# A change to a kernel

A Trainium2 kernel in Tile for eight cores. Each change is traced through the code before it is run; then its result is given, and at the end why.

## The inputs

From the reference program:

~~~python
D_MODEL = 1024
BATCH = 1
SEQ = 1024
DEPTH = 1
DEC_BATCH = 1
DEC_SEQ = 1024
PAST_LEN = 128
N_META = 16
GRID_W = 64
HEAD_DIM = 64
N_Q_HEADS = 8
N_KV_HEADS = 2
ATTN_WIDTH = N_Q_HEADS * HEAD_DIM
KV_WIDTH = N_KV_HEADS * HEAD_DIM
LRU_WIDTH = D_MODEL - ATTN_WIDTH
LRU_BLOCKS = 8
LRU_BLOCK_W = LRU_WIDTH // LRU_BLOCKS
IN_WIDTH = ATTN_WIDTH + 2 * KV_WIDTH + 2 * LRU_WIDTH
CONV_W = 4
CONV_LEFT = 2
LRU_C = 8.0
ROPE_AXIS_DIM = HEAD_DIM // 2
ROPE_THETA = 10000.0
Q_BLOCK = 128
FFN_HIDDEN = -(-8 * D_MODEL // (3 * 256)) * 256
EPS = 1e-6
kernel_name = "hymba_griffin_axial_gqa_encoder"
_drawn_inputs = setup_float32
def setup_float32(seed: int = 0) -> dict:
    key = jax.random.key(0)
    ks = jax.random.split(key, 24)
    f32 = jnp.float32
    nrm = lambda k, shape, scale: scale * jax.random.normal(k, shape, f32)
    gain = lambda k, shape: 1.0 + 0.02 * jax.random.normal(k, shape, f32)
    u = jax.random.uniform(ks[14], (DEPTH, 2, LRU_WIDTH), f32, minval=0.9, maxval=0.999)
    s = u ** (1.0 / LRU_C)
    lru_lam = jnp.log(s) - jnp.log1p(-s)
    return {
        "x_prompt": jax.random.normal(ks[0], (BATCH, SEQ, D_MODEL), f32),
        "x_sample": jax.random.normal(ks[1], (DEC_BATCH, DEC_SEQ, D_MODEL), f32),
        "meta_tokens": nrm(ks[2], (N_META, D_MODEL), 1.0),
        "norm_mix_g": gain(ks[3], (DEPTH, D_MODEL)),
        "w_in": nrm(ks[4], (DEPTH, D_MODEL, IN_WIDTH), D_MODEL ** -0.5),
        "q_norm_g": gain(ks[5], (DEPTH, HEAD_DIM)),
        "k_norm_g": gain(ks[6], (DEPTH, HEAD_DIM)),
        "conv_w": nrm(ks[7], (DEPTH, CONV_W, LRU_WIDTH), CONV_W ** -0.5),
        "conv_b": nrm(ks[8], (DEPTH, LRU_WIDTH), 0.01),
        "lru_w_a": nrm(ks[9], (DEPTH, 2, LRU_BLOCKS, LRU_BLOCK_W, LRU_BLOCK_W), LRU_BLOCK_W ** -0.5),
        "lru_b_a": nrm(ks[10], (DEPTH, 2, LRU_WIDTH), 0.01),
        "lru_w_x": nrm(ks[11], (DEPTH, 2, LRU_BLOCKS, LRU_BLOCK_W, LRU_BLOCK_W), LRU_BLOCK_W ** -0.5),
        "lru_b_x": nrm(ks[12], (DEPTH, 2, LRU_WIDTH), 0.01),
        "lru_lam": lru_lam,
        "attn_out_g": gain(ks[15], (DEPTH, ATTN_WIDTH)),
        "lru_out_g": gain(ks[16], (DEPTH, LRU_WIDTH)),
        "w_out": nrm(ks[17], (DEPTH, D_MODEL, D_MODEL), D_MODEL ** -0.5),
        "norm_ffn_g": gain(ks[18], (DEPTH, D_MODEL)),
        "w_gate_up": nrm(ks[19], (DEPTH, D_MODEL, 2 * FFN_HIDDEN), D_MODEL ** -0.5),
        "w_down": nrm(ks[20], (DEPTH, FFN_HIDDEN, D_MODEL), FFN_HIDDEN ** -0.5),
        "final_norm_g": gain(ks[21], (D_MODEL,)),
    }
def setup_float32(seed=0):
    import zlib
    import numpy as np
    out = dict(_drawn_inputs(seed))
    spreads = {}
    factors = {'q_norm_g': 4.66,
     'k_norm_g': 4.675,
     'lru_b_a': 21.95,
     'lru_b_x': 8.0,
     'attn_out_g': 14.993,
     'lru_out_g': 15.025,
     'norm_ffn_g': 5.18,
     'final_norm_g': 7.489}
    for name, (base, spread) in spreads.items():
        noise = np.random.default_rng([zlib.crc32(name.encode()), seed]).standard_normal(out[name].shape)
        drawn = base * np.exp(spread * noise) if base else spread * noise
        out[name] = __import__('jax').numpy.asarray(drawn.astype(out[name].dtype))
    for name, factor in factors.items():
        out[name] = (out[name] * factor).astype(out[name].dtype)
    return out
def setup_inputs():
    return {k: jnp.asarray(v).astype(jnp.bfloat16) for k, v in setup_float32(0).items()}
~~~

## The kernel

This version passes the check below. Parts that the changes do not touch are left out, as marked.

~~~python
import numpy as np
import concourse.bass as bass
from concourse import mybir
F32 = mybir.dt.float32
BF = mybir.dt.bfloat16
ACT = mybir.ActivationFunctionType
ALU = mybir.AluOpType
AX = mybir.AxisListType
EPS = 1e-6
D = 1024
NE = 24
TT = 256 + NE
GROUPS = [list(range(8))]
NW = 20
DEPTH = 3
KVW = 772
NRES = 7
def input_shard_spec():
    return {}
def _core_table():
# ... lines 21 to 30 left out
    is0 = (core == 0).astype(np.float32)[:, None]
# ... lines 32 to 34 left out
    return np.ascontiguousarray(np.concatenate([c, s, is0, 1 - is0, 1 - is7, is7, onef, oneb], 1).astype(np.float32))
def kernel(tc, ins, outs):
    nc = tc.nc
    V, S, G, T, SY = nc.vector, nc.scalar, nc.gpsimd, nc.tensor, nc.sync
# ... lines 39 to 45 left out
    xs = [ins["x_prompt"], ins["x_sample"]]
    import contextlib
    es = contextlib.ExitStack()
    with es:
        cst = es.enter_context(tc.sbuf_pool(name="cst", bufs=1))
        wp = es.enter_context(tc.sbuf_pool(name="wp", bufs=1))
        keep = es.enter_context(tc.sbuf_pool(name="keep", bufs=1))
        pp = es.enter_context(tc.psum_pool(name="pp", bufs=1))
        def ps(tag, shape, dt=F32, name="ps"):
            return pp.tile(shape, dt, name=name, tag=tag, bufs={"A": 2, "B": 2, "M": 1, "O": 1, "F": 2}[tag])
        x_sb = keep.tile([128, 3, D], BF, name="x_sb")
# ... lines 57 to 63 stand in the diff
        for s in range(2):
            SY.dma_start(out=x_sb[:, s, :], in_=xs[s][0, bass.ds(base, 128), :])
        S.dma_start(out=x_sb[0:16, 2, :], in_=ins["meta_tokens"][:, :])
        G.dma_start(out=x_sb[16:17, 2, :], in_=xs[0][0, 0:1, :])
        G.dma_start(out=x_sb[17:18, 2, :], in_=xs[1][0, 0:1, :])
# ... lines 69 to 80 stand in the diff
                dep(i, wring[-1 - DEPTH])
            return t
        def dep(i, j):
            tc.add_manual_dep(i.ins, j.ins.name, mybir.DependencyInfo(mybir.DependencyClass.Sync, mybir.DependencyReason.DATA), reason="order")
# ... lines 85 to 119 stand in the diff
        onesf = cst.tile([128, 128], F32, name="onesf")
        V.memset(onesf[:], 1.0)
        onesb = cst.tile([128, 1], BF, name="onesb")
        V.memset(onesb[:], 1.0)
        mhalf = cst.tile([128, 8], F32, name="mhalf")
        V.memset(mhalf[:], -0.5)
        rx = cst.tile([128, 3], F32, name="rx")
        ssx = cst.tile([128, 3], F32, name="ssx")
        V.memset(ssx[:], 1024.0)
# ... lines 129 to 134 stand in the diff
        V_m = keep.tile([16, 2, 65], BF, name="V_m")
        G.memset(kv_mine[:, 512:KVW], 1.0)
        G.memset(V_m[:], 1.0)
        wks = contextlib.ExitStack()
        wk = wks.enter_context(tc.sbuf_pool(name="wk", bufs=1))
# ... lines 140 to 148 stand in the diff
        for s in range(3):
            n = 128 if s < 2 else NE
            pt = ps("A", [128, 8, 128], BF, name="xtp")
            for k in range(8):
                T.transpose(pt[:, k, 0:n], x_sb[0:n, s, k * 128:(k + 1) * 128], idb[0:n, 0:n])
            if s == 1:
                for k in range(8):
                    S.activation(out=xT[:, k, 128:256], in_=pt[:, k, :], func=ACT.Copy, scale=gmix[:, k:k + 1])
            else:
                V.tensor_tensor(out=xT[:, :, s * 128:s * 128 + n], in0=pt[:, :, 0:n],
                                in1=gmix[:].unsqueeze(2).to_broadcast([128, 8, n]), op=ALU.mult)
        junk = wk.tile([128, D], BF, name="junk", tag="junk", bufs=1)
# ... lines 161 to 167 stand in the diff
            n = 128 if s < 2 else NE
            pk = ps("B", [128, 256], name="pk")
            for k in range(8):
                T.matmul(pk[0:n, :], lhsT=xT[:, k, s * 128:s * 128 + n], rhs=win[2][:, k, :], start=(k == 0), stop=(k == 7))
            V.tensor_scalar(out=kraw[0:n, s, :, :], in0=pk[0:n, 0:128].rearrange("p (v d) -> p v d", v=2), scalar1=rx[0:n, s:s + 1], scalar2=None, op0=ALU.mult)
            m = 128 if s < 2 else 16
            vdst = kv_mine[:, 512 + s * 130:642 + s * 130].rearrange("p (v d) -> p v d", v=2)[:, :, 0:64] if s < 2 else V_m[:, :, 0:64]
            S.activation(out=vdst, in_=pk[0:m, 128:256].rearrange("p (v d) -> p v d", v=2), func=ACT.Copy, scale=rx[0:m, s:s + 1])
        def swapped(ap, h):
            return ap.rearrange("p (x h i) -> p x h i", h=2, i=16)[:, :, h, :]
        CK = cst.tile([128, 3, 2, 64], F32, name="CK")
        SK = cst.tile([128, 3, 2, 64], F32, name="SK")
        CQ = cst.tile([128, 64], F32, name="CQ")
        SQ = cst.tile([128, 64], F32, name="SQ")
        G.memset(SK[:], 0.0)
        for g, C_, S_ in ((gk, CK[:, 0, 0, :], SK[:, 0, 0, :]), (gq, CQ[:], SQ[:])):
            V.tensor_tensor(out=C_, in0=tab[:, 0:64], in1=g[:], op=ALU.mult)
            for h in range(2):
                V.tensor_tensor(out=swapped(S_, h), in0=swapped(tab[:, 64:128], h), in1=swapped(g[:], 1 - h), op=ALU.mult)
        for s, v in ((0, 1), (1, 0), (1, 1)):
            G.tensor_copy(out=CK[:, s, v, :], in_=CK[:, 0, 0, :])
            G.tensor_copy(out=SK[:, s, v, :], in_=SK[:, 0, 0, :])
        for v in range(2):
            G.tensor_copy(out=CK[:, 2, v, :], in_=gk[:])
        kf = kraw[:].rearrange("p s v d -> p (s v d)")
        k6 = kf.rearrange("p (a d) -> p a d", d=64)
        ksq = wk.tile([128, 384], F32, name="ksq", tag="qs", bufs=4)
# ... lines 195 to 201 stand in the diff
        for h in range(2):
            V.tensor_tensor(out=swapped(kt2[:], h), in0=swapped(kf, 1 - h), in1=swapped(SK[:].rearrange("p s v d -> p (s v d)"), h), op=ALU.mult)
        V.tensor_tensor(out=kt1[:], in0=kt1[:], in1=kt2[:], op=ALU.add)
        V.tensor_tensor(out=krot[:, :, 0:64], in0=kt1[:].rearrange("p (a d) -> p a d", d=64),
                        in1=kss[:].unsqueeze(2).to_broadcast([128, 6, 64]), op=ALU.mult)
        V.tensor_copy(out=krot[:, :, 65:128], in_=krot[:, :, 0:63])
        pkt = ps("M", [128, 4, 128], BF, name="pkt")
        for a in range(4):
            T.transpose(pkt[:, a, :], krot[:, a, :], idb[:])
        V.tensor_copy(out=kv_mine[:, 0:512], in_=pkt[:].rearrange("p a t -> p (a t)"))
        pkm = ps("M", [128, 2, 16], BF, name="pkm")
        for a in range(2):
            T.transpose(pkm[:, a, :], krot[0:16, 4 + a, :], idb[0:16, 0:16])
        V.tensor_copy(out=kT_m[:], in_=pkm[:])
        with tc.collective(replica_groups=GROUPS, shared_outs=[kv_all[:]], sems=1) as cc:
            i0 = cc.remote_dma_broadcast_einops(kv_all[:], kv_mine[:], remote_sem=cc.sems[0], repeat="R p f -> S p R f")
            cc.wait_inc(cc.sems[0], i0, acquire=[kv_all[:]])
# ... lines 219 to 275 stand in the diff
            pq = ps("F", [128, 512], name="pq")
            for k in range(8):
                for c in range(2):
                    T.matmul(pq[:, c * 256:(c + 1) * 256], lhsT=xT[:, k, s * 128:(s + 1) * 128], rhs=win[c][:, k, :], start=(k == 0 and c == 0), stop=(k == 7), skip_group_check=True)
            t1 = wk.tile([128, 8, 64], F32, name="qt1_%d" % s, tag="qs", bufs=4)
            t2 = wk.tile([128, 8, 64], F32, name="qt2_%d" % s, tag="qs", bufs=4)
            qn = wk.tile([128, 8, 64], F32, name="qn%d" % s, tag="qs", bufs=4)
            qrot = wk.tile([128, 8, 128], BF, name="qrot%d" % s, tag="qrot")
            qss = wk.tile([128, 8], F32, name="qss%d" % s)
            G.memset(qrot[:, :, 64:65], 0.0)
            p8 = pq[:].rearrange("p (h d) -> p h d", h=8)
            S.activation(out=t1[:], in_=p8, func=ACT.Square, scale=rx[:, s:s + 1])
            V.tensor_reduce(out=qss[:], in_=t1[:], axis=AX.X, op=ALU.add)
            rsqrt(qss[:], qss[:], 1.0 / 64, 8)
            V.tensor_scalar(out=qss[:], in0=qss[:], scalar1=rx[:, s:s + 1], scalar2=None, op0=ALU.mult)
            V.tensor_tensor(out=qn[:], in0=p8, in1=qss[:].unsqueeze(2).to_broadcast([128, 8, 64]), op=ALU.mult)
            q4 = qn[:].rearrange("p h (a e i) -> p h a e i", a=2, e=2)
            t4 = t2[:].rearrange("p h (a e i) -> p h a e i", a=2, e=2)
            s4 = SQ[:].rearrange("p (a e i) -> p a e i", a=2, e=2)
            for h in range(2):
                E.tensor_tensor(out=t4[:, :, :, h, :], in0=q4[:, :, :, 1 - h, :], in1=s4[:, :, h, :].unsqueeze(1).to_broadcast([128, 8, 2, 16]), op=ALU.mult)
            E.tensor_tensor(out=t1[:], in0=qn[:], in1=CQ[:].unsqueeze(1).to_broadcast([128, 8, 64]), op=ALU.mult)
            E.tensor_tensor(out=t1[:], in0=t1[:], in1=t2[:], op=ALU.add)
            E.tensor_copy(out=qrot[:, :, 0:64], in_=t1[:])
            E.tensor_tensor(out=qrot[:, :, 65:128], in0=t1[:, :, 0:63], in1=qrot[:, :, 0:63], op=ALU.subtract)
            pqt = ps("M", [128, 8, 128], BF, name="pqt")
            for h in range(8):
# ... lines 303 to 350 stand in the diff
            sumt = X["sumt"]
            a_f = wk.tile([128, 4, 147], F32, name="a_f%d" % s)
            a_b = wk.tile([128, 4, 129], F32, name="a_b%d" % s)
            u_f = wk.tile([128, 4, 147], BF, name="u_f%d" % s)
            u_b = wk.tile([128, 4, 129], BF, name="u_b%d" % s)
            pay = wk.tile([128, 16], F32, name="pay%d" % s)
# ... lines 357 to 363 stand in the diff
            for d in range(2):
# ... lines 365 to 375 stand in the diff
            G.memset(a_f[:, :, 0:1], 0.0)
            G.memset(a_f[:, :, 18:19], 0.0)
            G.memset(a_b[:, :, 128:129], 0.0)
            G.memset(u_f[:, :, 18:19], 0.0)
            G.memset(u_b[:, :, 128:129], 0.0)
            h_f = wk.tile([128, 4, 147], F32, name="h_f", tag="hf", bufs=2)
            h_b = wk.tile([128, 4, 129], F32, name="h_b", tag="hb", bufs=2)
            V.tensor_tensor_scan(flat(h_f), flat(a_f), flat(u_f), 0.0, ALU.mult, ALU.add)
            V.tensor_tensor_scan(flat(h_b)[:, ::-1], flat(a_b)[:, ::-1], flat(u_b)[:, ::-1], 0.0, ALU.mult, ALU.add)
            V.tensor_copy(out=pay[:, 8:12], in_=h_f[:, :, 146])
# ... lines 386 to 388 left out
            G.memset(ta[:], 0.0)
            G.memset(tu[:], 0.0)
            V.tensor_copy(out=tu[:, 0, :, 0], in_=h_f[:, :, 15])
            recv = keep.tile([128, 8, 16], F32, name="recv%d" % s)
            with tc.collective(replica_groups=GROUPS, shared_outs=[recv[:]], sems=1) as cc:
                i0 = cc.remote_dma_broadcast_einops(recv[:], pay[:], remote_sem=cc.sems[0], repeat="R p f -> S p R f")
                cc.wait_inc(cc.sems[0], i0, acquire=[recv[:]])
            X.update(a=(a_f, a_b), u=(u_f, u_b), ta=ta, tu=tu, recv=recv)
        yg = keep.tile([128, 2, 4, 128], BF, name="yg")
        def lru_fold(s):
            X = L[s]
            ta, tu = X["ta"], X["tu"]
            u_f, u_b = X["u"]
            a_f, a_b = X["a"]
            tf = wk.tile([128, 2, 4, 9], F32, name="tf%d" % s)
            rv = X["recv"][:].rearrange("p r (w d c) -> p r w d c", w=2, d=2)
            for d in range(2):
                for w, dst in ((0, ta), (1, tu)):
                    src = rv[:, :, w, d, :] if d == 0 else rv[:, ::-1, w, d, :]
                    V.tensor_copy(out=dst[:, d, :, 1:9], in_=src.rearrange("p r c -> p c r"))
            V.tensor_tensor_scan(tf[:].rearrange("p d c j -> p (d c j)"), ta[:].rearrange("p d c j -> p (d c j)"), tu[:].rearrange("p d c j -> p (d c j)"), 0.0, ALU.mult, ALU.add)
            sel = wk.tile([128, 2, 4, 8], F32, name="sel%d" % s)
            V.tensor_tensor(out=sel[:], in0=tf[:, :, :, 0:8], in1=tab[:, 132:148].rearrange("p (d j) -> p d j", d=2).unsqueeze(2).to_broadcast([128, 2, 4, 8]), op=ALU.mult)
            cy = wk.tile([128, 2, 4], F32, name="cy%d" % s)
            V.tensor_reduce(out=cy[:], in_=sel[:], axis=AX.X, op=ALU.add)
# ... lines 414 to 417 left out
            V.tensor_tensor_scan(flat(g_f), flat(a_f), flat(u_f), 0.0, ALU.mult, ALU.add)
            V.tensor_tensor_scan(flat(g_b)[:, ::-1], flat(a_b)[:, ::-1], flat(u_b)[:, ::-1], 0.0, ALU.mult, ALU.add)
            y = wk.tile([128, 4, 128], BF, name="y%d" % s, tag="y")
            ts = slice(s * 128, s * 128 + 128)
            V.tensor_tensor(out=g_b[:, :, 0:128], in0=g_f[:, :, 19:147], in1=g_b[:, :, 0:128], op=ALU.add)
            V.tensor_tensor(out=yg[:, s], in0=g_b[:, :, 0:128], in1=glg[:, :, ts], op=ALU.mult)
            V.tensor_tensor(out=y[:], in0=g_b[:, :, 0:128], in1=gl[:, :, ts], op=ALU.mult)
            V.tensor_tensor(out=y[:], in0=y[:], in1=y[:], op=ALU.mult)
            pss = ps("M", [128, 1], name="pss")
            for c in range(4):
                T.matmul(pss[:], lhsT=y[:, c, :], rhs=onesb[:], start=(c == 0), stop=(c == 3))
            rsqrt(rl[:, s:s + 1], pss[:], 0.25 / 512, 1)
            V.tensor_scalar(out=rl[:, s:s + 1], in0=rl[:, s:s + 1], scalar1=0.5, scalar2=None, op0=ALU.mult)
        oT = keep.tile([128, 4, 2, 128], BF, name="oT")
        ssa = cst.tile([128, 2], F32, name="ssa")
        ra = cst.tile([128, 2], F32, name="ra")
        last = {}
        def attention(s):
            mx = wk.tile([128, 8, 2], F32, name="mx%d" % s)
            mxm = wk.tile([128, 8], F32, name="mxm%d" % s)
            mz = wk.tile([128, 8, 65], BF, name="mz%d" % s, tag="mz")
            G.memset(mz[:], 0.0)
            onat = wk.tile([128, 512], BF, name="onat", tag="onat", bufs=1)
            pm = ps("M", [128, 8, 16], name="pmeta")
            for h in range(8):
                T.matmul(pm[:, h, :], lhsT=qT[s][:, h, :], rhs=kT_m[:, h // 4, :], start=(h == 0), stop=True, skip_group_check=True)
            V.tensor_reduce(out=mxm[:], in_=pm[:], axis=AX.X, op=ALU.max, negate=True)
            for v in range(2):
                kc = (s * 2 + v) * 128
                vc = 512 + (s * 2 + v) * 65
                for h in range(4 * v, 4 * v + 4):
# ... lines 449 to 455 stand in the diff
                pmt = ps("M", [65, 4, 128], name="pmt")
                for h in range(4):
                    T.matmul(pmt[:, h, :], lhsT=mz[:, 4 * v + h, :], rhs=idb[:], start=(h == 0), stop=True, skip_group_check=True)
                S.copy(out=qT[s][64:65, hs, :], in_=pmt[64:65, :, :])
                po = ps("O", [128, 4, 65], name="po")
                qg = qT[s][:, hs, :].rearrange("p h t -> p (h t)")
                for t in range(9):
                    n = 128 if t else 16
                    pst = ps("B", [128, 512], name="pst")
                    lk = kv_all[:, t - 1, kc:kc + 128] if t else kT_m[:, v, :]
                    vv = kv_all[:, t - 1, vc:vc + 65] if t else V_m[:, v, :]
                    T.matmul(pst[0:n, :], lhsT=lk, rhs=qg, start=True, stop=True)
                    pT = wk.tile([128, 512], BF, name="pT", tag="pT", bufs=3)
                    S.activation(out=pT[0:n, :], in_=pst[0:n, :], func=ACT.Exp, scale=0.125)
                    for h in range(4):
                        T.matmul(po[:, h, :], lhsT=pT[0:n, h * 128:(h + 1) * 128], rhs=vv, start=(t == 0 and h == 0), stop=(t == 8), skip_group_check=True)
                rs = wk.tile([128, 4], F32, name="rs", tag="rs", bufs=2)
                V.reciprocal(out=rs[:], in_=po[:, :, 64])
                V.tensor_tensor(out=onat[:, v * 256:(v + 1) * 256].rearrange("p (h d) -> p h d", h=4), in0=po[:, :, 0:64], in1=rs[:].unsqueeze(2).to_broadcast([128, 4, 64]), op=ALU.mult)
            S.activation(out=junk[:, 0:512], in_=onat[:], func=ACT.Square, accum_out=ssa[:, s:s + 1])
            rsqrt(ra[:, s:s + 1], ssa[:, s:s + 1], 1.0 / 512, 1)
            pot = ps("M", [128, 4, 128], BF, name="pot")
            for k in range(4):
                T.transpose(pot[:, k, :], onat[:, k * 128:(k + 1) * 128], idb[:])
            V.tensor_tensor(out=oT[:, :, s, :], in0=pot[:], in1=gao.unsqueeze(2).to_broadcast([128, 4, 128]), op=ALU.mult)
        h = keep.tile([128, 2, D], F32, name="h")
        ssh = cst.tile([128, 2, 2], F32, name="ssh")
        rf = cst.tile([128, 2], F32, name="rf")
        x2T = keep.tile([128, 2, 8, 128], BF, name="x2T")
        def wout(s):
            for half in range(2):
                hs = slice(half * 512, half * 512 + 512)
                po = ps("A", [128, 512], name="pa_o")
                for k in range(4):
                    T.matmul(po[:], lhsT=oT[:, k, s, :], rhs=wo_ap(k, half), start=(k == 0), stop=(k == 3))
                V.scalar_tensor_tensor(out=h[:, s, hs], in0=po[:], scalar=ra[:, s:s + 1], in1=x_sb[:, s, hs], op0=ALU.mult, op1=ALU.add)
            for half in range(2):
                hs = slice(half * 512, half * 512 + 512)
                po = ps("A", [128, 512], name="pl_o")
                for k in range(4):
                    T.matmul(po[:], lhsT=yg[:, s, k, :], rhs=wo_ap(4 + k, half), start=(k == 0), stop=(k == 3))
                V.scalar_tensor_tensor(out=h[:, s, hs], in0=po[:], scalar=rl[:, s:s + 1], in1=h[:, s, hs], op0=ALU.mult, op1=ALU.add)
                S.activation(out=junk[:, hs], in_=h[:, s, hs], func=ACT.Square, accum_out=ssh[:, s, half:half + 1])
            V.tensor_tensor(out=rf[:, s:s + 1], in0=ssh[:, s, 0:1], in1=ssh[:, s, 1:2], op=ALU.add)
            rsqrt(rf[:, s:s + 1], rf[:, s:s + 1], 1.0 / D, 1)
            x2 = wk.tile([128, D], BF, name="x2", tag="qs", bufs=4)
            V.tensor_scalar(out=x2[:], in0=h[:, s, :], scalar1=rf[:, s:s + 1], scalar2=None, op0=ALU.mult)
            pt = ps("M", [128, 8, 128], BF, name="x2p")
# ... lines 504 to 520 stand in the diff
        ff = es.enter_context(tc.sbuf_pool(name="ff", bufs=1, reuse_waits="tile"))
        junk2 = ff.tile([128, D], BF, name="junk2")
        gfin = ff.tile([128, D], BF, name="gfin")
        SY.dma_start(out=gfin[:], in_=ins["final_norm_g"][:].partition_broadcast(128))
        ssf = cst.tile([128, 2, 2], F32, name="ssf")
        rfin = cst.tile([128, 2], F32, name="rfin")
        gus = [{j: gu[j] for j in range(11)}, {j: gu[j] for j in range(NRES, 11)}]
        for s in range(2):
            actT = ff.tile([128, 22, 128], BF, name="actT%d" % s)
            for jj in range(11):
# ... lines 531 to 537 stand in the diff
                        for k in range(8):
                            T.matmul(pf[:, i, two, :], lhsT=gus[s][j][two][:, k, i * 128:i * 128 + 128], rhs=x2T[:, s, k, :], start=(k == 0), stop=(k == 7), skip_group_check=True)
                th = ff.tile([128, 2, 128], F32, name="th", tag="th", bufs=3)
                tg = ff.tile([128, 2, 128], F32, name="tg", tag="tg", bufs=3)
                S.activation(out=th[:], in_=pf[:, :, 0, :], func=ACT.Tanh, scale=0.5)
                V.scalar_tensor_tensor(out=tg[:], in0=th[:], scalar=1.0, in1=pf[:, :, 0, :], op0=ALU.add, op1=ALU.mult)
                V.tensor_tensor(out=actT[:, 2 * j:2 * j + 2, :], in0=tg[:], in1=pf[:, :, 1, :], op=ALU.mult)
            pd = [ps("F", [128, 512], name="pd") for _ in range(2)]
            for q in range(22):
                i = q if s == 0 else (10 - q // 2) * 2 + q % 2
                for half in range(2):
                    T.matmul(pd[half][:], lhsT=actT[:, i, :], rhs=dn[i // 2][:, (i % 2) * 4 + half * 2:(i % 2) * 4 + half * 2 + 2, :], start=(q == 0), stop=(q == 21))
            for half in range(2):
                hs = slice(half * 512, half * 512 + 512)
                V.scalar_tensor_tensor(out=h[:, s, hs], in0=pd[half][:], scalar=0.5, in1=h[:, s, hs], op0=ALU.mult, op1=ALU.add)
                S.activation(out=junk2[:, hs], in_=h[:, s, hs], func=ACT.Square, accum_out=ssf[:, s, half:half + 1])
            V.tensor_tensor(out=rfin[:, s:s + 1], in0=ssf[:, s, 0:1], in1=ssf[:, s, 1:2], op=ALU.add)
            rsqrt(rfin[:, s:s + 1], rfin[:, s:s + 1], 1.0 / D, 1)
            V.tensor_tensor(out=h[:, s, :], in0=h[:, s, :], in1=gfin[:], op=ALU.mult)
            ym = ff.tile([128, D], BF, name="ym%d" % s)
            V.tensor_scalar(out=ym[:], in0=h[:, s, :], scalar1=rfin[:, s:s + 1], scalar2=None, op0=ALU.mult)
            ya = ff.tile([128, 8, D], BF, name="ya", tag="ya", bufs=1)
            with tc.collective(replica_groups=GROUPS, shared_outs=[ya[:]], sems=1) as cc:
                i0 = cc.remote_dma_broadcast_einops(ya[:], ym[:], remote_sem=cc.sems[0], repeat="R p f -> S p R f")
                cc.wait_inc(cc.sems[0], i0, acquire=[ya[:]])
            S.dma_start(out=outs[s][0].rearrange("(r p) d -> p r d", r=8), in_=ya[:])
~~~

## The check

Each version is built for the chip and then run in the instruction-level simulator with its race detector on. The run must end, and the outputs must be finite and agree with the reference within bounds. A version can fail by a data race, a semaphore race, a deadlock, NaN or inf, wrong values, a read of memory that it has not written, or a refusal by the build. The simulator fills memory that was never written with NaN and refuses most reads of bytes that still belong to an earlier tile. Tile gives a tile its slot at its first write; tiles of one tag take their slots in the order in which the code first writes them, while other ready work may be reordered; a deadlock over slots is found when the kernel is built.

## Change 1, to the kernel above

~~~diff
--- before.py
+++ after.py
@@ -57,7 +57,9 @@
         tab = cst.tile([128, TW], F32, name="tab")
         idf = cst.tile([128, 128], F32, name="idf")
         idb = cst.tile([128, 128], BF, name="idb")
-        prow = cst.tile([68, 128], BF, name="prow")
+        prow0 = cst.tile([8, 128], BF, name="prow0")
+        prow1 = cst.tile([44, 128], BF, name="prow1")
+        prow2 = cst.tile([16, 128], BF, name="prow2")
         gq = cst.tile([128, 64], BF, name="gq")
         gk = cst.tile([128, 64], BF, name="gk")
         S.dma_start(out=idf[:], in_=ident_d[:, :])
@@ -69,12 +71,16 @@
         for s in range(2):
             G.dma_start(out=x_sb[18 + 2 * s:20 + 2 * s, 2, :], in_=xs[s][0, bass.ds(prv, 2), :])
             G.dma_start(out=x_sb[22 + s:23 + s, 2, :], in_=xs[s][0, bass.ds(nxt, 1), :])
-        def prm_load(r0, n, ap, eng=SY):
-            eng.dma_start(out=prow[r0:r0 + n, :], in_=ap)
-        prm_load(0, 8, ins["norm_mix_g"][0, :].rearrange("(k p) -> k p", p=128), S)
+        S.dma_start(out=prow0[:], in_=ins["norm_mix_g"][0, :].rearrange("(k p) -> k p", p=128))
+        for r0, n, ap in ((0, 16, ins["conv_w"][0].rearrange("j (c p) -> (j c) p", p=128)),
+                          (16, 4, ins["conv_b"][0, :].rearrange("(k p) -> k p", p=128)),
+                          (20, 8, ins["lru_b_a"][0].rearrange("d (c p) -> (d c) p", p=128)),
+                          (28, 8, ins["lru_b_x"][0].rearrange("d (c p) -> (d c) p", p=128)),
+                          (36, 8, ins["lru_lam"][0].rearrange("d (c p) -> (d c) p", p=128))):
+            S.dma_start(out=prow1[r0:r0 + n, :], in_=ap)
         wring = []
-        def wload(name, src):
-            t = wp.tile([128, 8, 256], BF, name=name, tag="w", bufs=NW)
+        def wload(name, src, pool=None):
+            t = wp.tile([128, 8, 256], BF, name=name, tag="w", bufs=NW) if pool is None else pool.tile([128, 8, 256], BF, name=name, tag="wr", bufs=7)
             i = SY.dma_start(out=t[:] if len(src.shape) == 3 and src.shape[1] == 8 else t[:].rearrange("p (k h) n -> p k (h n)", k=2), in_=src)
             wring.append(i)
             if len(wring) > DEPTH:
@@ -85,35 +91,31 @@
         win = {}
         def load_win(c):
             win[c] = wload("win%d" % c, ins["w_in"][0, :, c * 256:(c + 1) * 256].rearrange("(k p) n -> p k n", p=128))
-        load_win(2)
+        load_win(3)
         SY.dma_start(out=tab[:], in_=table[bass.ds(base, 128), :])
-        SY.dma_start(out=gk[:], in_=ins["k_norm_g"][0, :].partition_broadcast(128))
-        SY.dma_start(out=gq[:], in_=ins["q_norm_g"][0, :].partition_broadcast(128))
-        load_win(3)
         load_win(4)
-        prm_load(8, 8, ins["norm_ffn_g"][0, :].rearrange("(k p) -> k p", p=128))
-        prm_load(16, 4, ins["attn_out_g"][0, :].rearrange("(k p) -> k p", p=128))
-        prm_load(20, 4, ins["lru_out_g"][0, :].rearrange("(k p) -> k p", p=128))
-        prm_load(24, 16, ins["conv_w"][0].rearrange("j (c p) -> (j c) p", p=128))
-        prm_load(40, 4, ins["conv_b"][0, :].rearrange("(k p) -> k p", p=128))
-        prm_load(44, 8, ins["lru_b_a"][0].rearrange("d (c p) -> (d c) p", p=128))
-        prm_load(52, 8, ins["lru_b_x"][0].rearrange("d (c p) -> (d c) p", p=128))
-        prm_load(60, 8, ins["lru_lam"][0].rearrange("d (c p) -> (d c) p", p=128))
-        load_win(0)
-        load_win(1)
         wbd = cst.tile([128, 2, 8, 128], BF, name="wbd")
         G.memset(wbd[:], 0.0)
         for gi, nm in enumerate(("lru_w_a", "lru_w_x")):
             for half in range(2):
                 src = ins[nm][0].rearrange("d (t h) i j -> h i (d t) j", h=2)[half]
                 SY.dma_start(out=wbd[half * 64:half * 64 + 64, gi, :, half * 64:half * 64 + 64], in_=src)
+        SY.dma_start(out=gk[:], in_=ins["k_norm_g"][0, :].partition_broadcast(128))
+        load_win(2)
+        SY.dma_start(out=gq[:], in_=ins["q_norm_g"][0, :].partition_broadcast(128))
+        for r0, n, ap in ((0, 8, ins["norm_ffn_g"][0, :].rearrange("(k p) -> k p", p=128)),
+                          (8, 4, ins["attn_out_g"][0, :].rearrange("(k p) -> k p", p=128)),
+                          (12, 4, ins["lru_out_g"][0, :].rearrange("(k p) -> k p", p=128))):
+            SY.dma_start(out=prow2[r0:r0 + n, :], in_=ap)
         load_win(5)
         load_win(6)
+        load_win(0)
+        load_win(1)
         def wo_ap(k, half):
             return wo[k // 2][:, (k % 2) * 4 + half * 2:(k % 2) * 4 + half * 2 + 2, :]
         gusrc = ins["w_gate_up"][0].rearrange("(k p) (two n) -> p k two n", p=128, two=2)
-        def load_gu(j, tagn=""):
-            return [wload("gu%s%d_%d" % (tagn, j, two), gusrc[:, :, two, j * 256:(j + 1) * 256]) for two in range(2)]
+        def load_gu(j, tagn="", pool=None):
+            return [wload("gu%s%d_%d" % (tagn, j, two), gusrc[:, :, two, j * 256:(j + 1) * 256], pool) for two in range(2)]
         def load_k2(name, src):
             return wload(name, src.rearrange("(k p) n -> p k n", p=128))
         V.tensor_copy(out=idb[:], in_=idf[:])
@@ -129,6 +131,9 @@
         def rsqrt(out, ss, scale, n):
             V.tensor_scalar(out=out, in0=ss, scalar1=scale, scalar2=EPS, op0=ALU.mult, op1=ALU.add)
             G.tensor_tensor(out=out, in0=out, in1=mhalf[:, 0:n], op=ALU.pow)
+        def arsqrt(out, ss, scale):
+            S.activation(out=out, in_=ss, func=ACT.Ln, scale=scale, bias=epst[:])
+            S.activation(out=out, in_=out, func=ACT.Exp, scale=-0.5)
         kv_mine = keep.tile([128, KVW], BF, name="kv_mine")
         kv_all = keep.tile([128, 8, KVW], BF, name="kv_all")
         kT_m = keep.tile([128, 2, 16], BF, name="kT_m")
@@ -140,9 +145,11 @@
         krot = wk.tile([128, 6, 128], BF, name="krot")
         G.memset(krot[:, :, 64:65], 1.0)
         warm = cst.tile([128, 1], F32, name="warm")
-        S.activation(out=warm[:], in_=mhalf[:, 0:1], func=ACT.Square)
+        epst = cst.tile([128, 1], F32, name="epst")
+        V.memset(epst[:], EPS)
+        S.activation(out=warm[:], in_=onesf[:, 0:1], func=ACT.Ln)
         p0 = ps("M", [128, 8], BF, name="p0")
-        T.transpose(p0[:, 0:8], prow[0:8, :], idb[0:8, 0:8])
+        T.transpose(p0[:, 0:8], prow0[:], idb[0:8, 0:8])
         gmix = cst.tile([128, 8], F32, name="gmix")
         V.tensor_copy(out=gmix[:], in_=p0[:, 0:8])
         xT = keep.tile([128, 8, TT], BF, name="xT")
@@ -161,7 +168,88 @@
         for s in range(3):
             n = 128 if s < 2 else NE
             S.activation(out=junk[0:n, :], in_=x_sb[0:n, s, :], func=ACT.Square, accum_out=ssx[0:n, s:s + 1])
-        rsqrt(rx[:], ssx[:], 1.0 / D, 3)
+        arsqrt(rx[:], ssx[:], 1.0 / D)
+        p1 = ps("M", [128, 44], BF, name="p1")
+        T.transpose(p1[:], prow1[:], idb[0:44, 0:44])
+        prm = cst.tile([128, 44], F32, name="prm")
+        V.tensor_copy(out=prm[:], in_=p1[:])
+        hba = cst.tile([128, 16], F32, name="hba")
+        V.tensor_scalar(out=hba[:], in0=prm[:, 20:36], scalar1=0.5, scalar2=None, op0=ALU.mult)
+        lam = prm[:, 36:44]
+        e1 = wk.tile([128, 8], F32, name="e1")
+        e2 = wk.tile([128, 8], F32, name="e2")
+        S.activation(out=e1[:], in_=lam, func=ACT.Abs)
+        S.activation(out=e1[:], in_=e1[:], func=ACT.Exp, scale=-1.0)
+        S.activation(out=e1[:], in_=e1[:], func=ACT.Ln, bias=onesf[:, 0:1])
+        V.tensor_scalar(out=e2[:], in0=lam, scalar1=-1.0, scalar2=0.0, op0=ALU.mult, op1=ALU.max)
+        V.tensor_tensor(out=e1[:], in0=e1[:], in1=e2[:], op=ALU.add)
+        sh = cst.tile([128, 8], F32, name="sh")
+        s64 = cst.tile([128, 8], F32, name="s64")
+        V.tensor_scalar(out=sh[:], in0=e1[:], scalar1=-4.0, scalar2=None, op0=ALU.mult)
+        V.tensor_scalar(out=s64[:], in0=sh[:], scalar1=128.0, scalar2=None, op0=ALU.mult)
+        dcv = cst.tile([128, 16, 128], BF, name="dcv")
+        for a in range(16):
+            V.tensor_scalar(out=dcv[:, a, :], in0=idb[:], scalar1=prm[:, a:a + 1], scalar2=None, op0=ALU.mult)
+        diag = wk.tile([128, TT], F32, name="diag", tag="dR")
+        for s in range(3):
+            n = 128 if s < 2 else NE
+            V.tensor_scalar(out=diag[:, s * 128:s * 128 + n], in0=idf[:, 0:n], scalar1=rx[:, s:s + 1], scalar2=None, op0=ALU.mult)
+        prb = ps("M", [128, TT], name="prb")
+        T.matmul(prb[:], lhsT=onesf[:], rhs=diag[:], start=True, stop=True)
+        Rb = wk.tile([128, TT], F32, name="Rb", tag="dR2")
+        S.copy(out=Rb[:], in_=prb[:])
+        slab = [wk.tile([128, 4, 150], BF, name="slab%d" % s) for s in range(2)]
+        ext = wk.tile([128, 4, NE], BF, name="ext")
+        for s in range(2):
+            G.memset(slab[s][:, :, 0:2], 0.0)
+        for c in range(4):
+            pl = ps("AB"[c % 2], [128, TT], name="pl")
+            for k in range(8):
+                T.matmul(pl[:], lhsT=win[3 + c // 2][:, k, (c % 2) * 128:(c % 2) * 128 + 128], rhs=xT[:, k, :], start=(k == 0), stop=(k == 7))
+            for s in range(2):
+                V.tensor_tensor(out=slab[s][:, c, 21:149], in0=pl[:, s * 128:s * 128 + 128], in1=Rb[:, s * 128:s * 128 + 128], op=ALU.mult)
+            V.tensor_tensor(out=ext[:, c, :], in0=pl[:, 256:TT], in1=Rb[:, 256:TT], op=ALU.mult)
+        is0, not0, not7 = tab[:, 128:129], tab[:, 129:130], tab[:, 130:131]
+        emt = wk.tile([128, 4, 2], BF, name="emt")
+        epv = wk.tile([128, 4, 6], BF, name="epv")
+        G.tensor_scalar(out=emt[:], in0=ext[:, :, 14:16], scalar1=is0, scalar2=None, op0=ALU.mult)
+        G.tensor_scalar(out=epv[:, :, 0:4], in0=ext[:, :, 18:22], scalar1=not0, scalar2=None, op0=ALU.mult)
+        for s in range(2):
+            G.tensor_copy(out=slab[s][:, :, 2:18], in_=ext[:, :, 0:16])
+            G.tensor_copy(out=slab[s][:, :, 18:19], in_=ext[:, :, 16 + s:17 + s])
+            G.tensor_tensor(out=slab[s][:, :, 19:21], in0=epv[:, :, 2 * s:2 * s + 2], in1=emt[:], op=ALU.add)
+            G.tensor_scalar(out=slab[s][:, :, 149:150], in0=ext[:, :, 22 + s:23 + s], scalar1=not7, scalar2=None, op0=ALU.mult)
+        L = [{}, {}]
+        rl = cst.tile([128, 2], F32, name="rl")
+        def flat(t):
+            return t[:].rearrange("p c t -> p (c t)")
+        def lru_gates(s):
+            cc_ = wk.tile([128, 4, 147], BF, name="cc%d" % s)
+            tr_f = wk.tile([128, 4, 147], F32, name="tr_f", tag="hf", bufs=2)
+            tr_b = wk.tile([128, 4, 128], F32, name="tr_b", tag="hb", bufs=2)
+            ti_f = wk.tile([128, 4, 147], BF, name="ti_f%d" % s)
+            ti_b = wk.tile([128, 4, 128], BF, name="ti_b%d" % s)
+            sumt = wk.tile([128, 8], F32, name="sumt%d" % s)
+            for cp in range(2):
+                pc = ps("F", [128, 2, 147], name="pc")
+                for ci in range(2):
+                    c = cp * 2 + ci
+                    for j in range(4):
+                        T.matmul(pc[:, ci, :], lhsT=dcv[:, j * 4 + c, :], rhs=slab[s][:, c, j:j + 147], start=(j == 0), stop=(j == 3), skip_group_check=True)
+                    V.tensor_scalar(out=cc_[:, c, :], in0=pc[:, ci, :], scalar1=prm[:, 16 + c:17 + c], scalar2=None, op0=ALU.add)
+            for c in range(4):
+                for d in range(2):
+                    n, o = ((147, 0), (128, 19))[d]
+                    pgt = ps("F", [128, 2, 147], name="pgt")
+                    for gi in range(2):
+                        T.matmul(pgt[:, gi, 0:n], lhsT=wbd[:, gi, d * 4 + c, :], rhs=cc_[:, c, o:147], start=True, stop=True, skip_group_check=True)
+                    for gi in range(2):
+                        bias = hba[:, gi * 8 + d * 4 + c:gi * 8 + d * 4 + c + 1]
+                        dst = ((tr_f, ti_f), (tr_b, ti_b))[d][gi][:, c, :]
+                        kw = dict(accum_out=sumt[:, 4 * d + c:4 * d + c + 1]) if gi == 0 else {}
+                        S.activation(out=dst, in_=pgt[:, gi, 0:n], func=ACT.Tanh, bias=bias, scale=0.5, **kw)
+            L[s].update(cc=cc_, tr=(tr_f, tr_b), ti=(ti_f, ti_b), sumt=sumt)
+        lru_gates(0)
         kraw = wk.tile([128, 3, 2, 64], F32, name="kraw", tag="qs", bufs=4)
         V.memset(kraw[:, 2, :, :], 1.0)
         for s in (0, 1, 2):
@@ -195,7 +283,7 @@
         V.tensor_tensor(out=ksq[:], in0=kf, in1=kf, op=ALU.mult)
         kss = wk.tile([128, 6], F32, name="kss")
         V.tensor_reduce(out=kss[:], in_=ksq[:].rearrange("p (a d) -> p a d", d=64), axis=AX.X, op=ALU.add)
-        rsqrt(kss[:], kss[:], 1.0 / 64, 6)
+        arsqrt(kss[:], kss[:], 1.0 / 64)
         kt1 = wk.tile([128, 384], F32, name="kt1", tag="qs", bufs=4)
         kt2 = wk.tile([128, 384], F32, name="kt2", tag="qs", bufs=4)
         V.tensor_tensor(out=kt1[:], in0=kf, in1=CK[:].rearrange("p s v d -> p (s v d)"), op=ALU.mult)
@@ -219,57 +307,22 @@
         wo = [load_k2("wo%d" % c, ins["w_out"][0, c * 256:(c + 1) * 256, :]) for c in range(4)]
         gu = [load_gu(j) for j in range(11)]
         dn = [load_k2("dn%d" % j, ins["w_down"][0, j * 256:(j + 1) * 256, :]) for j in range(11)]
-        p1 = ps("M", [128, 68], BF, name="p1")
-        T.transpose(p1[:], prow[:], idb[0:68, 0:68])
-        prm = cst.tile([128, 68], F32, name="prm")
-        V.tensor_copy(out=prm[:], in_=p1[:])
-        gffn, gao, glo = prm[:, 8:16], prm[:, 16:20], prm[:, 20:24]
-        hba = cst.tile([128, 16], F32, name="hba")
-        V.tensor_scalar(out=hba[:], in0=prm[:, 44:60], scalar1=0.5, scalar2=None, op0=ALU.mult)
-        lam = prm[:, 60:68]
-        e1 = wk.tile([128, 8], F32, name="e1")
-        e2 = wk.tile([128, 8], F32, name="e2")
-        S.activation(out=e1[:], in_=lam, func=ACT.Abs)
-        S.activation(out=e1[:], in_=e1[:], func=ACT.Exp, scale=-1.0)
-        S.activation(out=e1[:], in_=e1[:], func=ACT.Ln, bias=onesf[:, 0:1])
-        V.tensor_scalar(out=e2[:], in0=lam, scalar1=-1.0, scalar2=0.0, op0=ALU.mult, op1=ALU.max)
-        V.tensor_tensor(out=e1[:], in0=e1[:], in1=e2[:], op=ALU.add)
-        sh = cst.tile([128, 8], F32, name="sh")
-        s64 = cst.tile([128, 8], F32, name="s64")
-        V.tensor_scalar(out=sh[:], in0=e1[:], scalar1=-4.0, scalar2=None, op0=ALU.mult)
-        V.tensor_scalar(out=s64[:], in0=sh[:], scalar1=128.0, scalar2=None, op0=ALU.mult)
-        dcv = cst.tile([128, 16, 128], BF, name="dcv")
-        for a in range(16):
-            G.tensor_scalar(out=dcv[:, a, :], in0=idb[:], scalar1=prm[:, 24 + a:25 + a], scalar2=None, op0=ALU.mult)
-        diag = wk.tile([128, TT], F32, name="diag", tag="dR")
-        for s in range(3):
-            n = 128 if s < 2 else NE
-            V.tensor_scalar(out=diag[:, s * 128:s * 128 + n], in0=idf[:, 0:n], scalar1=rx[:, s:s + 1], scalar2=None, op0=ALU.mult)
-        prb = ps("M", [128, TT], name="prb")
-        T.matmul(prb[:], lhsT=onesf[:], rhs=diag[:], start=True, stop=True)
-        Rb = wk.tile([128, TT], F32, name="Rb", tag="dR2")
-        S.copy(out=Rb[:], in_=prb[:])
-        slab = [wk.tile([128, 4, 150], BF, name="slab%d" % s) for s in range(2)]
-        ext = wk.tile([128, 4, NE], BF, name="ext")
-        for s in range(2):
-            G.memset(slab[s][:, :, 0:2], 0.0)
+        gl = wk.tile([128, 4, 256], BF, name="gl")
+        glg = wk.tile([128, 4, 256], BF, name="glg")
+        p2 = ps("M", [128, 16], BF, name="p2")
+        T.transpose(p2[:], prow2[:], idb[0:16, 0:16])
+        prm2 = cst.tile([128, 16], F32, name="prm2")
+        V.tensor_copy(out=prm2[:], in_=p2[:])
+        gffn, gao, glo = prm2[:, 0:8], prm2[:, 8:12], prm2[:, 12:16]
         for c in range(4):
-            pl = ps("AB"[c % 2], [128, TT], name="pl")
+            pg = ps("AB"[c % 2], [128, 256], name="pg")
             for k in range(8):
-                T.matmul(pl[:], lhsT=win[3 + c // 2][:, k, (c % 2) * 128:(c % 2) * 128 + 128], rhs=xT[:, k, :], start=(k == 0), stop=(k == 7))
-            for s in range(2):
-                V.tensor_tensor(out=slab[s][:, c, 21:149], in0=pl[:, s * 128:s * 128 + 128], in1=Rb[:, s * 128:s * 128 + 128], op=ALU.mult)
-            V.tensor_tensor(out=ext[:, c, :], in0=pl[:, 256:TT], in1=Rb[:, 256:TT], op=ALU.mult)
-        is0, not0, not7 = tab[:, 128:129], tab[:, 129:130], tab[:, 130:131]
-        emt = wk.tile([128, 4, 2], BF, name="emt")
-        epv = wk.tile([128, 4, 6], BF, name="epv")
-        G.tensor_scalar(out=emt[:], in0=ext[:, :, 14:16], scalar1=is0, scalar2=None, op0=ALU.mult)
-        G.tensor_scalar(out=epv[:, :, 0:4], in0=ext[:, :, 18:22], scalar1=not0, scalar2=None, op0=ALU.mult)
-        for s in range(2):
-            G.tensor_copy(out=slab[s][:, :, 2:18], in_=ext[:, :, 0:16])
-            G.tensor_copy(out=slab[s][:, :, 18:19], in_=ext[:, :, 16 + s:17 + s])
-            G.tensor_tensor(out=slab[s][:, :, 19:21], in0=epv[:, :, 2 * s:2 * s + 2], in1=emt[:], op=ALU.add)
-            G.tensor_scalar(out=slab[s][:, :, 149:150], in0=ext[:, :, 22 + s:23 + s], scalar1=not7, scalar2=None, op0=ALU.mult)
+                lastpe = T.matmul(pg[:], lhsT=win[5 + c // 2][:, k, (c % 2) * 128:(c % 2) * 128 + 128], rhs=xT[:, k, 0:256], start=(k == 0), stop=(k == 7))
+            gx = wk.tile([128, 256], F32, name="gx", tag="gx", bufs=2)
+            V.tensor_tensor(out=gx[:], in0=pg[:], in1=Rb[:, 0:256], op=ALU.mult)
+            S.activation(out=gl[:, c, :], in_=gx[:], func=ACT.Gelu_apprx_tanh)
+        for c in range(4):
+            V.tensor_scalar(out=glg[:, c, :], in0=gl[:, c, :], scalar1=glo[:, c:c + 1], scalar2=None, op0=ALU.mult)
         qT = [keep.tile([128, 8, 128], BF, name="qT%d" % s) for s in range(2)]
         def q_part(s):
             E = V if s == 0 else G
@@ -303,48 +356,8 @@
                 T.transpose(pqt[:, h, :], qrot[:, h, :], idb[:])
             S.copy(out=qT[s][:], in_=pqt[:])
         q_part(0)
-        gl = wk.tile([128, 4, 256], BF, name="gl")
-        glg = wk.tile([128, 4, 256], BF, name="glg")
-        for c in range(4):
-            pg = ps("AB"[c % 2], [128, 256], name="pg")
-            for k in range(8):
-                lastpe = T.matmul(pg[:], lhsT=win[5 + c // 2][:, k, (c % 2) * 128:(c % 2) * 128 + 128], rhs=xT[:, k, 0:256], start=(k == 0), stop=(k == 7))
-            gx = wk.tile([128, 256], F32, name="gx", tag="gx", bufs=2)
-            V.tensor_tensor(out=gx[:], in0=pg[:], in1=Rb[:, 0:256], op=ALU.mult)
-            S.activation(out=gl[:, c, :], in_=gx[:], func=ACT.Gelu_apprx_tanh)
-        for c in range(4):
-            V.tensor_scalar(out=glg[:, c, :], in0=gl[:, c, :], scalar1=glo[:, c:c + 1], scalar2=None, op0=ALU.mult)
+        lru_gates(1)
         q_part(1)
-        L = [{}, {}]
-        rl = cst.tile([128, 2], F32, name="rl")
-        def flat(t):
-            return t[:].rearrange("p c t -> p (c t)")
-        def lru_gates(s):
-            cc_ = wk.tile([128, 4, 147], BF, name="cc%d" % s)
-            tr_f = wk.tile([128, 4, 147], F32, name="tr_f", tag="hf", bufs=2)
-            tr_b = wk.tile([128, 4, 128], F32, name="tr_b", tag="hb", bufs=2)
-            ti_f = wk.tile([128, 4, 147], BF, name="ti_f%d" % s)
-            ti_b = wk.tile([128, 4, 128], BF, name="ti_b%d" % s)
-            sumt = wk.tile([128, 8], F32, name="sumt%d" % s)
-            for cp in range(2):
-                pc = ps("F", [128, 2, 147], name="pc")
-                for ci in range(2):
-                    c = cp * 2 + ci
-                    for j in range(4):
-                        T.matmul(pc[:, ci, :], lhsT=dcv[:, j * 4 + c, :], rhs=slab[s][:, c, j:j + 147], start=(j == 0), stop=(j == 3), skip_group_check=True)
-                    S.activation(out=cc_[:, c, :], in_=pc[:, ci, :], func=ACT.Identity, bias=prm[:, 40 + c:41 + c])
-            for c in range(4):
-                for d in range(2):
-                    n, o = ((147, 0), (128, 19))[d]
-                    pgt = ps("F", [128, 2, 147], name="pgt")
-                    for gi in range(2):
-                        T.matmul(pgt[:, gi, 0:n], lhsT=wbd[:, gi, d * 4 + c, :], rhs=cc_[:, c, o:147], start=True, stop=True, skip_group_check=True)
-                    for gi in range(2):
-                        bias = hba[:, gi * 8 + d * 4 + c:gi * 8 + d * 4 + c + 1]
-                        dst = ((tr_f, ti_f), (tr_b, ti_b))[d][gi][:, c, :]
-                        kw = dict(accum_out=sumt[:, 4 + c:5 + c]) if (d == 1 and gi == 0) else {}
-                        S.activation(out=dst, in_=pgt[:, gi, 0:n], func=ACT.Tanh, bias=bias, scale=0.5, **kw)
-            L[s].update(cc=cc_, tr=(tr_f, tr_b), ti=(ti_f, ti_b), sumt=sumt)
         def lru_local(s):
             X = L[s]
             tr_f, tr_b = X["tr"]
@@ -357,7 +370,9 @@
             for c in range(4):
                 S.activation(out=a_f[:, c, :], in_=tr_f[:, c, :], func=ACT.Exp, bias=sh[:, c:c + 1], scale=sh[:, c:c + 1])
                 S.activation(out=a_b[:, c, 0:128], in_=tr_b[:, c, :], func=ACT.Exp, bias=sh[:, 4 + c:5 + c], scale=sh[:, 4 + c:5 + c])
-            V.tensor_reduce(out=sumt[:, 0:4], in_=tr_f[:, :, 19:147], axis=AX.X, op=ALU.add)
+            msum = wk.tile([128, 4], F32, name="msum%d" % s)
+            V.tensor_reduce(out=msum[:], in_=tr_f[:, :, 0:19], axis=AX.X, op=ALU.add)
+            V.tensor_tensor(out=sumt[:, 0:4], in0=sumt[:, 0:4], in1=msum[:], op=ALU.subtract)
             V.tensor_tensor(out=sumt[:], in0=sumt[:], in1=sh[:], op=ALU.mult)
             V.tensor_tensor(out=sumt[:], in0=sumt[:], in1=s64[:], op=ALU.add)
             S.activation(out=pay[:, 0:8], in_=sumt[:], func=ACT.Exp)
@@ -365,11 +380,11 @@
                 a, u, ti, n = ((a_f, u_f, X["ti"][0], 147), (a_b, u_b, X["ti"][1], 128))[d]
                 cv = X["cc"][:, :, 147 - n:147]
                 om = wk.tile([128, 4, 147], F32, name="om", tag="om", bufs=1)
-                V.tensor_tensor(out=om[:, :, 0:n], in0=a[:, :, 0:n], in1=a[:, :, 0:n], op=ALU.mult)
-                V.tensor_scalar(out=om[:, :, 0:n], in0=om[:, :, 0:n], scalar1=-1.0, scalar2=-1.0, op0=ALU.add, op1=ALU.mult)
-                V.tensor_scalar(out=om[:, :, 0:n], in0=om[:, :, 0:n], scalar1=0.0, scalar2=None, op0=ALU.max)
+                V.scalar_tensor_tensor(out=om[:, :, 0:n], in0=a[:, :, 0:n], scalar=-1.0, in1=a[:, :, 0:n], op0=ALU.mult, op1=ALU.mult)
+                V.tensor_scalar(out=om[:, :, 0:n], in0=om[:, :, 0:n], scalar1=1.0, scalar2=1e-30, op0=ALU.add, op1=ALU.max)
                 mu = wk.tile([128, 4, 147], BF, name="mu", tag="mu", bufs=1)
-                S.activation(out=mu[:, :, 0:n], in_=om[:, :, 0:n], func=ACT.Sqrt)
+                S.activation(out=om[:, :, 0:n], in_=om[:, :, 0:n], func=ACT.Ln)
+                S.activation(out=mu[:, :, 0:n], in_=om[:, :, 0:n], func=ACT.Exp, scale=0.5)
                 V.tensor_scalar(out=ti[:], in0=ti[:], scalar1=1.0, scalar2=None, op0=ALU.add)
                 V.tensor_tensor(out=ti[:], in0=ti[:], in1=cv, op=ALU.mult)
                 V.tensor_tensor(out=u[:, :, 0:n], in0=mu[:, :, 0:n], in1=ti[:], op=ALU.mult)
@@ -449,7 +464,7 @@
                     for half in range(2):
                         pn = ps("A", [128, 512], name="pn")
                         T.matmul(pn[:], lhsT=qT[s][:, h, :], rhs=kv_all[:, half * 4:half * 4 + 4, kc:kc + 128], start=True, stop=True)
-                        last["max%d" % s] = V.tensor_reduce(out=mx[:, h, half:half + 1], in_=pn[:], axis=AX.X, op=ALU.max, negate=True)
+                        last["max%d%d" % (s, v)] = V.tensor_reduce(out=mx[:, h, half:half + 1], in_=pn[:], axis=AX.X, op=ALU.max, negate=True)
                 hs = slice(4 * v, 4 * v + 4)
                 V.tensor_tensor(out=mx[:, hs, 0], in0=mx[:, hs, 0], in1=mx[:, hs, 1], op=ALU.min)
                 V.tensor_tensor(out=mz[:, hs, 64], in0=mx[:, hs, 0], in1=mxm[:, hs], op=ALU.min)
@@ -504,17 +519,15 @@
             for k in range(8):
                 T.transpose(pt[:, k, :], x2[:, k * 128:(k + 1) * 128], idb[:])
             V.tensor_tensor(out=x2T[:, s], in0=pt[:], in1=gffn.unsqueeze(2).to_broadcast([128, 8, 128]), op=ALU.mult)
-        lru_gates(0)
+        lru_local(0)
         with tc.issue_after(lastpe.ins):
             attention(0)
-        lru_gates(1)
-        lru_local(0)
-        with tc.issue_after(last["max0"].ins):
+        with tc.issue_after(last["max00"].ins):
             lru_fold(0)
         wout(0)
+        lru_local(1)
         attention(1)
-        lru_local(1)
-        with tc.issue_after(last["max1"].ins):
+        with tc.issue_after(last["max10"].ins):
             lru_fold(1)
         wout(1)
         wks.close()
@@ -531,7 +544,7 @@
                 j = jj if s == 0 else 10 - jj
                 if s == 0 and jj == 10:
                     for q in range(NRES - 1, -1, -1):
-                        gus[1][q] = load_gu(q, "r")
+                        gus[1][q] = load_gu(q, "r", ff)
                 pf = ps("F" if s == 0 else "AB"[jj % 2], [128, 2, 2, 128], name="pf")
                 for i in range(2):
                     for two in range(2):
~~~

### Trace

1. The hunks in order:
- `prow` [68,128] splits into `prow0` [8], `prow1` [44] and `prow2` [16].
- Row loads are rewritten, and `wload` gains a pool argument with tag "wr", bufs=7.
- Window loads are reordered to 3,4,2,5,6,0,1, and `load_gu` gets `pool`.
- `arsqrt` (Ln, Exp) and `epst` are added. `warm` becomes Ln, and `p0` reads `prow0`.
- The parameter, slab and gate code moves ahead of K. `cc_` is evacuated on V, and `accum_out` is given for both directions.
- `kss` uses `arsqrt`. `p2`/`prm2` and the gelu block come before `q_part`, with `lru_gates(1)` between the two calls.
- `msum` is added; `om`/`mu` use Ln and Exp.
- The `last` keys and the phase order change.
- The FFN reloads go to pool `ff`.

2. Row indices. `prow1` rows are conv_w 0–15, conv_b 16–19, b_a 20–27, b_x 28–35, lam 36–43, all 44 written. Reads are `prm[:, a:a + 1]` for a<16, `prm[:, 16 + c:17 + c]`, `prm[:, 20:36]` and `prm[:, 36:44]`. `prow2` holds 8+4+4 rows, and `prm2` is sliced 0:8, 8:12, 12:16. Transposes use `idb[0:44, 0:44]` and `idb[0:16, 0:16]`. All match.

3. `arsqrt`. `V.memset(epst[:], EPS)` is traced before the first call. Rows 24–127 of `ssx` column 2 hold 1024.0, and `kraw[:, 2]` is preset to 1.0, so each Ln input is positive. `exp(-0.5*ln(v))` is the inverse root. `warm` reads `onesf`, written earlier. The step closes.

4. Moved code. Are its inputs produced earlier? `Rb` needs `rx`, which precedes it. `slab` needs `win[3]`, `win[4]`, `xT` and `tab`, all loaded above. `lru_gates(0)` needs `wbd`, `dcv`, `hba`, `prm`, all above it. `glo` comes from `prm2` before `glg`. `lastpe` is set in the gelu block, before `issue_after(lastpe.ins)`. V, not G, reads PSUM in the `cc_` evacuation, with an SBUF [128,1] scalar, which is legal.

5. Gate sums. With d=0 the accumulator sums 147 columns into `sumt[:, c]`; `msum` sums columns 0:19 and is subtracted, leaving 19:147 as before. With d=1 the index is 4+c over 128 columns, unchanged. All eight cells are written. For `om`, (a·−1)·a = −a², then +1, max 1e-30: Ln is at least about −69, and exp(0.5·) is finite. Columns 0 and 18 are zeroed in `a_f` afterwards, as before.

6. Tag "hf", two slots. `tr_f`(0) takes slot 0 and `tr_f`(1) slot 1. `h_f`(0) waits for `tr_f`(0), whose last reads, Exp and the `msum` reduce, precede it in `lru_local(0)`. If the left-out `g_f` uses this tag, it takes `h_f`(0)'s slot after the `pay`/`tu` copies; those reads need nothing from phase 1. `h_f`(1) follows `tr_f`(1)'s reads. "hb" behaves alike. No cycle.

7. `last["max00"]` and `last["max10"]` are set by `attention(0)` and `attention(1)` at v=0, before their uses. `lru_fold(0)` follows `lru_local(0)`. The `recv` exchange is traced before the fold.

8. Tag "w", 20 slots: 7 windows, 4 `wo`, 22 `gu`, 11 `dn` = 44 tiles. Tiles 21–27 replace windows and 28–31 replace `wo`. Tiles 32–44 replace tiles 12–24, which are gu0_0 through gu6_0. Does s=0 free those? `gus[1]` keeps original tiles only for j=7..10, so gu0–gu6 end with s=0. The `dn` loads all come before the reloads. Closed.

9. Tag "wr": reloads q=6..0, two tiles each, 14 over 7 slots. The eighth, gu r3_1, waits for r6_0, read in s=1 at j=6. That read needs only r6, already loaded. The last reuse likewise waits on r3_0 or an older tile. SY has no later DMA that s=1 needs for those reads. No slot cycle.

10. Space for "wr": is there room? Bytes per partition, small tiles rounded to 32.
- `wp`: 20·4096 = 81920.
- `keep`: x_sb 6144, kv_mine 1568, kv_all 12352, kT_m 64, V_m 288, xT 4480, qT 4096, recv 1024, yg 2048, oT 2048, h 8192, x2T 4096 = 46400.
- `cst`: tab 608 (148 columns), idf 512, idb 256, prows 768, gq and gk 256, wbd 4096, onesf 512, onesb, mhalf, rx, ssx 128, warm, epst, gmix 96, prm 192, hba 64, sh and s64 64, dcv 4096, rl 32, CK and SK 3072, CQ and SQ 512, prm2 64, ssa, ra, ssh, rf, ssf, rfin 192 = 15520.

These three live to the end: 143840.

11. `ff`: junk2 2048, gfin 2048, actT 2·5632 = 11264, th 3072, tg 3072, ym 4096, ya 16384, and now wr 7·4096 = 28672. The sum is 70656, where it was 41984. Distinct names without a `tag` must be distinct slots, since `qT0`/`qT1` and `slab0`/`slab1` are alive together with bufs=1. The total is 143840+70656 = 214496.

12. The Trainium skill's SBUF page gives 224 KiB active minus 16 KiB of descriptor scratch, about 208 KiB = 212992 bytes. The sum is 1504 bytes over. Does rounding explain it? Removing all rounding of small tiles saves under 500 bytes, leaving more than 1000 over. Does `wks.close()` help? Yes, and it is already counted: no `wk` tile is in the total.

13. Cross-check with `wk`. The printed tiles come to roughly 66600 bytes: qs 8192, hf 4736, hb 4160, a_f 4736, a_b 4160, gl and glg 4096, pT 3072 and the rest. With 143840 that is about 210400, inside 212992, so the limit is consistent with the earlier phase. `wk` leaves only about 2.5 KB, and `ff` is about 4 KB larger than `wk`. The page's "about" for 208 KiB is the only slack in this finding.

14. Weighing. Indices, slot rings, operand legality and numerics close. The one fault is pool `ff`: `tag="wr", bufs=7` adds 28 KiB beside `ya`, and the residents plus `ff` exceed the usable partition by about 1.5 KB. It would be met at allocation, before any run, on every schedule. The forecast is a refusal for lack of SBUF space, with doubt over the exact limit.

Verdict before the run: the build refuses it (chance of passing: 33 in 100).

### Result

The version was refused by the build.

~~~text
ValueError: Not enough space for pool "ff" with 69 kb per partition, max_allocated=0 in MemoryType.SB. There was 67.375 kb per partition left
Pool allocated at kernel.py:598
~~~

## Trying a fix

Steps 10 to 12 found this fault. The message's 69 kb is step 11's 70656 bytes for pool "ff"; the 67.375 kb left is 68992 bytes. The shortfall is 1664 bytes. One 4096-byte slot fewer in tag "wr" covers it and keeps the change.

~~~diff
--- before.py
+++ after.py
@@ -81,5 +81,5 @@
         wring = []
         def wload(name, src, pool=None):
-            t = wp.tile([128, 8, 256], BF, name=name, tag="w", bufs=NW) if pool is None else pool.tile([128, 8, 256], BF, name=name, tag="wr", bufs=7)
+            t = wp.tile([128, 8, 256], BF, name=name, tag="w", bufs=NW) if pool is None else pool.tile([128, 8, 256], BF, name=name, tag="wr", bufs=6)
             i = SY.dma_start(out=t[:] if len(src.shape) == 3 and src.shape[1] == 8 else t[:].rearrange("p (k h) n -> p k (h n)", k=2), in_=src)
             wring.append(i)
~~~

Pool "ff" falls to 66560 bytes, 65 kb, and leaves 2432 of the 68992 free. The 14 reloads now share six slots: the seventh, r3_0, waits for the s=1 reads of r6_0, which need only the already loaded r6 pair and no later SY transfer. That adds no cycle. The remaining doubt is a fault the refusal hid, such as the order over tags "hf" and "hb" or a race in the reordered phases. Chance of passing: 77 in 100.

The patched version passed the check.

The patched version passed, which confirms that the shortage in `ff` was the fault and that no other fault hid behind the refusal in the check; it was not run on a chip. The patch cures the fault for the check. It gives up one slot: r3_0, the seventh reload, now waits for the s=1 reads of r6_0. Cutting `bufs` of both `th` and `tg` to 2 would also free enough, 2048 bytes, but was not run.

## Why change 1 failed

The rule comes from the language: a tag reserves its `bufs` slots at the size of its largest tile, whether or not all are in use at once. So `tag="wr", bufs=7` costs seven full weight tiles on top of the 41984 bytes of the other `ff` tiles. Before the change the same reloads used tag "w" in `wp`, whose 20 slots were already paid for, and `ff` needed only 41 KiB.

On a chip. The build refuses this version, so no program exists and nothing reaches a chip.

The trace in hindsight. The forecast was right. Steps 10 to 12 decided it, and step 11's sum for `ff` holds exactly. Step 12's "1504 bytes over" is false: the message gives 1664. The missing 160 bytes are outside `ff`: taking 208 KiB as the limit, the residents are 144000, while the printed tiles recount to step 10's 143840; the printed code does not show where the rest lies.

Step 13's "The printed tiles come to roughly 66600 bytes" is false: the printed `wk` tiles recount to about 65536 with 32-byte rounding. Against the printed tiles `ff` is 5 KB larger, not 4; left-out tiles such as `ta` and `tu` add to `wk` and narrow that gap by an amount the printed code does not settle. For the same reason its sentence that the page's "about" is "the only slack in this finding" is false: tiles in left-out lines could also change the sums.

Step 6 leaned on the left-out `g_f`. The refusal settles that `ff` does not fit; the patched version's pass supports the ring, index and operand steps.

To carry over. When a change moves reloads from an existing slot ring to a new tag in another pool, add `bufs` times the tile size to that pool's sum and compare it with what the pools still open leave per partition.
